# A change to a kernel

A Trainium2 kernel in Tile. Each change is traced through the code before it is run; then its result is given, and at the end why.

## The inputs

From the reference program:

~~~python
D_MODEL = 1024
BATCH = 1
SEQ = 1024
DEPTH = 1
GRID_W = 64
N_HEADS_A = 8
HEAD_DIM = 64
W_ATTN = N_HEADS_A * HEAD_DIM
WIN_H = 8
WIN_W = 16
N_BLOCKS_B = 8
BLOCK_W = 64
W_LRU = N_BLOCKS_B * BLOCK_W
CONV_W = 4
C_LRU = 8.0
SPLITS = (W_ATTN, W_ATTN, W_ATTN, W_ATTN, W_LRU, W_LRU, D_MODEL, D_MODEL)
D_IN = sum(SPLITS)
ALPHA = (2 * DEPTH) ** 0.25
BETA = (8 * DEPTH) ** -0.25
LN_EPS = 1e-5
kernel_name = "hybrid_natten_rglru_deepnorm_encoder"
_drawn_inputs = setup_inputs
def setup_inputs(seed: int = 0) -> dict:
    key = jax.random.key(seed)
    ks = jax.random.split(key, 16)
    f32 = jnp.float32
    D = D_MODEL
    x = jax.random.normal(ks[0], (BATCH, SEQ, D), f32)
    emb_ln_g = 1.0 + 0.01 * jax.random.normal(ks[1], (D,), f32)
    emb_ln_b = 0.01 * jax.random.normal(ks[2], (D,), f32)
    w_in = jax.random.normal(ks[3], (DEPTH, D, D_IN), f32) * D ** -0.5
    rpb = 0.1 * jax.random.normal(ks[4], (DEPTH, N_HEADS_A, 2 * WIN_H - 1, 2 * WIN_W - 1), f32)
    conv_w = jax.random.normal(ks[5], (DEPTH, CONV_W, W_LRU), f32) * CONV_W ** -0.5
    conv_b = 0.01 * jax.random.normal(ks[6], (DEPTH, W_LRU), f32)
    lru_gate_w = jax.random.normal(ks[7], (DEPTH, 2, 2, N_BLOCKS_B, BLOCK_W, BLOCK_W), f32) * BLOCK_W ** -0.5
    lru_gate_b = 0.01 * jax.random.normal(ks[8], (DEPTH, 2, 2, N_BLOCKS_B, BLOCK_W), f32)
    a_c = jax.random.uniform(ks[9], (DEPTH, 2, W_LRU), f32, 0.9, 0.999)
    a_base = a_c ** (1.0 / C_LRU)
    lru_lambda = jnp.log(a_base) - jnp.log1p(-a_base)
    w_branch_attn = jax.random.normal(ks[10], (DEPTH, W_ATTN, D), f32) * (W_ATTN ** -0.5) * BETA
    w_branch_lru = jax.random.normal(ks[11], (DEPTH, W_LRU, D), f32) * (W_LRU ** -0.5) * BETA
    b_merge = 0.01 * jax.random.normal(ks[12], (DEPTH, 2, D), f32)
    w_out = jax.random.normal(ks[13], (DEPTH, D, D), f32) * (D ** -0.5) * BETA
    ln_g = 1.0 + 0.01 * jax.random.normal(ks[14], (DEPTH, D), f32)
    ln_b = 0.01 * jax.random.normal(ks[15], (DEPTH, D), f32)
    return {"x": x, "emb_ln_g": emb_ln_g, "emb_ln_b": emb_ln_b, "w_in": w_in, "rpb": rpb,
            "conv_w": conv_w, "conv_b": conv_b, "lru_gate_w": lru_gate_w, "lru_gate_b": lru_gate_b,
            "lru_lambda": lru_lambda, "w_branch_attn": w_branch_attn, "w_branch_lru": w_branch_lru,
            "b_merge": b_merge, "w_out": w_out, "ln_g": ln_g, "ln_b": ln_b}
def setup_inputs(seed=0):
    import zlib
    import numpy as np
    out = dict(_drawn_inputs(seed))
    spreads = {}
    factors = {'emb_ln_g': 5.257,
     'emb_ln_b': 4.091,
     'rpb': 8.0,
     'conv_b': 5.943,
     'lru_gate_b': 64.0,
     'w_branch_attn': 3.997,
     'b_merge': 35.963,
     'ln_g': 33.115,
     'ln_b': 32.956}
    for name, (base, spread) in spreads.items():
        noise = np.random.default_rng([zlib.crc32(name.encode()), seed]).standard_normal(out[name].shape)
        drawn = base * np.exp(spread * noise) if base else spread * noise
        out[name] = __import__('jax').numpy.asarray(drawn.astype(out[name].dtype))
    for name, factor in factors.items():
        out[name] = (out[name] * factor).astype(out[name].dtype)
    return out
~~~

## The kernel

This version passes the check below. Parts that the changes do not touch are left out, as marked.

~~~python
import math
from contextlib import ExitStack
import concourse.bass as bass
import concourse.tile as tile
from concourse import mybir
from concourse._compat import with_exitstack
from concourse.masks import make_identity
F32 = mybir.dt.float32
F32R = mybir.dt.float32r
AF = mybir.ActivationFunctionType
ALU = mybir.AluOpType
P = 128
S = 1024
D = 1024
NK = D // P
H = 8
DH = 64
GR, GC = 16, 64
NT = S // P
HALF = 512
ALPHA = 2.0 ** 0.25
EPS = 1e-5
C_LRU = 8.0
N_PAIR = 14
LEAD, QKP, POOLED = 2, 6, 4
LATE = 11
WARM = 70
LRU_SLOTS = [(0, 0, 'c'), (1, 0, 0), (2, 0, 1), (2, 1, 'c'), (3, 1, 0), (4, 1, 1), (5, 2, 'c'), (6, 2, 0), (7, 2, 1), (7, 3, 'c'), (9, 3, 0), (10, 3, 1)]
BW0, BW1, BWE = 11 * 32, 12 * 32, 256
BIAS_W = BW0 + BW1 + 2 * BWE
SM_CW, SM_CB, SM_GB, SM_LAM, SM_BM, SM_N = 0, 16, 20, 36, 44, 60
TILES = ([(slice(0, 16), slice(0, 8))]
         + [(slice(8 * r, 8 * r + 8), slice(8 + 16 * j, 24 + 16 * j)) for r in range(2) for j in range(3)]
         + [(slice(0, 16), slice(56, 64))])
def ordered(g, n):
    edge = (0, P) if n == 0 else (3 * P, 4 * P)
    inner = (P, 4 * P) if n == 0 else (0, 3 * P)
    return [(edge, "p (r c) -> p r c", dict(c=8), g[:, :, 0:8] if n == 0 else g[:, :, 56:64]),
            (inner, "p (j r c) -> p j r c", dict(r=8, c=16),
             g[:, 8 * n:8 * n + 8, 8:56].rearrange("p r (j c) -> p j r c", c=16))]
def grid(ap):
    return ap.rearrange("p (r c) -> p r c", c=GC)
@with_exitstack
def encoder_kernel(ctx, tc, x, gb, w_qk, w_v, w_s, w_ba, w_bb, w_gate, smalls, bias, w_out, out):
    nc = tc.nc
    V, A, G, PE, SP = nc.vector, nc.scalar, nc.gpsimd, nc.tensor, nc.sync
    def pool(name, side="left", **kw):
        return tc.alloc_tile_pool(name=name, bufs=1, side=side, reuse_waits="tile", **kw)
    ps = tc.alloc_tile_pool(name="ps", bufs=8, space=bass.MemoryType.PSUM)
    dram = tc.alloc_tile_pool(name="dram", bufs=1, space=bass.MemoryType.DRAM)
# ... lines 51 to 53 left out
    def bank(name):
        return ps.tile([P, HALF], F32, tag="bank", name=name)
    h_d = dram.tile([NT, P, D], F32, name="h_d")
    v_d = dram.tile([GR, GC, H, 2 * DH], F32, name="v_d")
    q_d = dram.tile([4, 2, 2, DH, S], F32, name="q_d")
    k_d = dram.tile([4, 2, P, S], F32, name="k_d")
    za_d = dram.tile([4, P, S], F32, name="za_d")
    zb_d = dram.tile([4, P, S], F32, name="zb_d")
    yb_d = dram.tile([4, P, S], F32, name="yb_d")
    ga_d = dram.tile([NK, P, S], F32, name="ga_d")
    gb_d = dram.tile([NK, P, S], F32, name="gb_d")
    ident = cst.tile([P, P], F32, name="ident")
    make_identity(nc, ident[:])
    eps_t = cst.tile([P, 1], F32, name="eps_t")
    V.memset(eps_t[:], EPS)
    warm = cst.tile([P, 1], F32, name="warm")
    A.activation(warm[:], eps_t[:], AF.Sqrt)
    sm = cst.tile([P, SM_N], F32, name="sm")
    def pair(pl, shape, name, **kw):
        return [pl.tile(shape, F32R, name=f"{name}_{c}", **({**kw, "tag": kw["tag"] + c} if "tag" in kw else kw))
                for c in "hl"]
# ... lines 75 to 78 left out
    blocks = [[B11, B12], [B21, B22]]
    def lo_of(eng, lo, full, hi):
        eng.tensor_tensor(lo, full, hi.bitcast(F32), ALU.subtract)
    def mm3(o, ops, quantum=None, late=False):
        prods = [[(lh, rh), (ll, rh), (lh, rl)] for (lh, ll), (rh, rl) in ops]
        if late:
            prods = [[p[:2] for p in prods], [p[2:] for p in prods]]
            prods = prods[0] + prods[1]
        prods = [p for q in prods for p in q]
        for i, (a, b) in enumerate(prods):
            PE.matmul(o, a, b, start=(i == 0), stop=(i == len(prods) - 1))
            if quantum and i % quantum == quantum - 1:
                yield
    def run(gen):
        for _ in gen:
            pass
    wpl = pool("wpl", "right")
    def plain_w(src, nk, name):
        st = wpl.tile([P, nk, P], F32, tag="ws", bufs=2, name=name + "_s")
        hi, lo = pair(wpl, [P, nk, P], name, tag="w", bufs=2)
        SP.dma_start(st[:], src)
        A.copy(hi[:], st[:])
        lo_of(G, lo[:], st[:], hi[:])
        return hi, lo
    qk_w = {}
    def qk_prep(m):
        if m < 8:
            qk_w[m] = plain_w(w_qk[m], NK, f"wqk{m}")
    ln = pool("ln")
    wv = pair(ln, [P, NK, HALF], "wv")
    gb_t = ln.tile([P, 2, D], F32, name="gb_t")
    def layer_norm(pl, z, g, b, o, name, tmp, pooled=False, parts=1, chunks=2, done=None):
        st = pl.tile([P, 4, 6], F32, tag="st", bufs=3, name=name + "st")
        mv = pl.tile([P, 2], F32, tag="mv", bufs=3, name=name + "mv")
        sd = pl.tile([P, 1], F32, tag="sd", bufs=3, name=name + "sd")
        ve = pl.tile([P, 2], F32, tag="ve", bufs=3, name=name + "ve")
# ... lines 115 to 134 left out
    def layer_norm_last(pl, z, gb, r, dst):
        st = pl.tile([P, 4, 6], F32, name="last_st")
        mv = pl.tile([P, 2], F32, name="last_mv")
        sd, v1, v2 = (pl.tile([P, 1], F32, name=f"last_{c}") for c in range(3))
# ... lines 139 to 146 left out
        cuts = [(c * 256, (c + 1) * 256) for c in range(4)]
# ... lines 148 to 155 left out
    def load_x(i):
        xs[i] = ln.tile([P, D], F32, tag="x", bufs=3, name=f"x{i}")
        if i == 0:
            for c in range(2):
                SP.dma_start(xs[i][:, c * HALF:(c + 1) * HALF], x[i][:, c * HALF:(c + 1) * HALF])
        else:
            SP.dma_start(xs[i][:], x[i])
    def load_wv(c):
        sl = slice(2 * c, 2 * c + 2)
        st = ln.tile([P, 2, HALF], F32, tag="wvs", bufs=4, name=f"wvs{c}")
        SP.dma_start(st[:], w_v[:, sl, :])
        A.copy(wv[0][:, sl, :], st[:])
        lo_of(V if c == 3 else G, wv[1][:, sl, :], st[:], wv[0][:, sl, :])
    zero = ln.tile([P, P], mybir.dt.bfloat16, name="zero")
    G.memset(zero[:], 0.0)
    clock = bank("clock")
    for _ in range(WARM):
# ... lines 173 to 181 left out
    def ln_stage(i):
        if i + 2 < NT:
            load_x(i + 2)
        h = ln.tile([P, D], F32, tag="h", bufs=2, name=f"h{i}")
        layer_norm(ln, xs[i][:], gb_t[:, 0, :], gb_t[:, 1, :], h[:], f"ln{i}", xs[i][:], pooled=i >= POOLED, parts=2 if i < 2 else 1)
        SP.dma_start(h_d[i], h[:])
        ti = slice((i % 4) * P, (i % 4 + 1) * P)
        for kk in range(2):
            tp = bank(f"tp{i}_{kk}")
            for k4 in range(4):
                k = 4 * kk + k4
                PE.transpose(tp[:, k4 * P:(k4 + 1) * P], h[:, k * P:(k + 1) * P], ident[:])
            src = tp[:].rearrange("p (k t) -> p k t", k=4)
            hi, lo = blocks[kk][i // 4]
            A.copy(hi[:, :, ti], src)
            lo_of(V, lo[:, :, ti], src, hi[:, :, ti])
    def v_stage(i):
        ti = slice((i % 4) * P, (i % 4 + 1) * P)
        o = bank(f"v{i}")
        yield from mm3(o[:], [([t[:, k, ti] for t in blocks[kk][i // 4]], [t[:, 4 * kk + k, :] for t in wv])
                              for kk in range(2) for k in range(4)], quantum=12, late=i == 0)
        yield
        vs = ln.tile([P, H, 2, DH], F32R, tag="vs", bufs=2, name=f"vs{i}")
        src = o[:].rearrange("p (h d) -> p h d", d=DH)
        A.copy(vs[:, :, 0, :], src)
        lo_of(V, vs[:, :, 1, :], src, vs[:, :, 0, :])
        rows, cols = TILES[i]
        SP.dma_start(v_d[rows, cols], vs[:].rearrange("p h z d -> p h (z d)").bitcast(F32))
    ln_stage(0)
    for i in range(NT):
        v = v_stage(i)
        next(v)
        if i < LEAD:
            next(v)
            next(v)
        if i + 1 < NT:
            ln_stage(i + 1)
        run(v)
# ... lines 220 to 223 left out
    ht = pool("ht")
    T1 = pair(ht, [P, 4, HALF], "t1")
    T2 = pair(ht, [P, 4, HALF], "t2")
    T3 = pair(ht, [P, 4, HALF], "t3")
    T4 = pair(ht, [P, 4, HALF], "t4")
    def t_stage(k):
        def f(t):
            return t[:, k, :].bitcast(F32)
        t1, t2, tt, tu = (qkp.tile([P, HALF], F32, tag=f"tt{c}", name=f"tt{c}_{k}") for c in range(4))
# ... lines 233 to 242 left out
        for t, (hi, lo) in ((t1, T1), (t2, T2), (tt, T3), (tu, T4)):
# ... lines 244 to 246 left out
    OPS = ("a11", "a12", "s4", "s2", "s1", "s3", "a22")
    s_w = {}
    def s_prep(p):
        if p >= N_PAIR:
            return
        st = [wsp.tile([P, 2, 4, P], F32, tag=f"a{c}", name=f"a{p}_{c}") for c in range(2)]
# ... lines 253 to 255 left out
        s = [wsp.tile([P, 4, P], F32, tag=f"s{c}", name=f"s{p}_{c}") for c in range(4)]
# ... lines 257 to 266 left out
    def s_run(p, consume):
        w = s_w.pop(p)
        def product(a, b):
            o = bank(f"{a}_{p}")
            run(mm3(o[:], [([t[:, k, :] for t in w[a]], [t[:, k, :] for t in b]) for k in range(4)]))
            return o
        u1, u2, u3, u4 = (ev.tile([P, HALF], F32, tag=f"u{c}", name=f"u{c}_{p}") for c in range(1, 5))
# ... lines 274 to 283 left out
    for m in range(8):
# ... lines 285 to 287 left out
        hi, lo = (qkp.tile([P, S], F32R, tag="qk" + c, bufs=2, name=f"qk{c}{m}") for c in "hl")
        for n in range(2):
            o = bank(f"qk{m}_{n}")
            run(mm3(o[:], [([t[:, 4 * kk + k, :] for t in qk_w[m]], [t[:, k, :] for t in blocks[kk][n]])
                           for kk in range(2) for k in range(4)]))
            if m < 4:
                sl = slice(n * HALF, (n + 1) * HALF)
                A.activation(hi[:, sl], o[:], AF.Copy, scale=0.125)
                V.scalar_tensor_tensor(lo[:, sl], o[:], 0.125, hi[:, sl].bitcast(F32), ALU.mult, ALU.subtract)
            else:
                for ((a, b), form, kw, dh), (_, _, _, dl) in zip(ordered(grid(hi[:]), n), ordered(grid(lo[:]), n)):
                    src = o[:, a:b].rearrange(form, **kw)
                    A.copy(dh, src)
                    lo_of(V, dl, src, dh)
        for z, t in enumerate((hi, lo)):
            if m < 4:
                SP.dma_start(q_d[m, :, z], t[:].bitcast(F32))
            else:
                SP.dma_start(k_d[m - 4, z], t[:].bitcast(F32))
        if m % 2 == 0:
            t_stage(m // 2)
# ... lines 309 to 313 left out
    sp = lru.tile([P, 8], F32, name="sp")
    nsp = lru.tile([P, 8], F32, name="nsp")
    t0, t1, t2 = (lru.tile([P, 8], F32, name=f"sp{c}") for c in range(3))
    lam = sm[:, SM_LAM:SM_LAM + 8]
    V.tensor_scalar(t0[:], lam, -1.0, None, ALU.mult)
    V.tensor_tensor(t0[:], lam, t0[:], ALU.min)
    A.activation(t0[:], t0[:], AF.Exp)
# ... lines 321 to 330 left out
    V.scalar_tensor_tensor(t0[:], t2[:], 2.0, t0[:], ALU.mult, ALU.add)
    V.tensor_scalar(sp[:], t0[:], C_LRU, None, ALU.mult)
    V.tensor_scalar(nsp[:], t0[:], -C_LRU, None, ALU.mult)
    ups, ucs, hsum = {}, {}, {}
    def value(name, add, o):
        c = ev.tile([P, HALF], F32, tag="ct", bufs=2, name=name)
        V.tensor_tensor(c[:], add[:], o[:], ALU.add)
        return c[:]
    def take_u(m0):
        for m in (m0, m0 + 1):
            up = lru.tile([P, S + 3], F32, tag="up", bufs=2, name=f"up{m}")
            V.memset(up[:, 0:2], 0.0)
            V.memset(up[:, S + 2:S + 3], 0.0)
            ups[m] = up
        def consume(mi, n, add, o):
            for (a, b), form, kw, dst in ordered(grid(ups[m0 + mi][:, 2:2 + S]), n):
                src = o[:, a:b].rearrange(form, **kw)
                V.tensor_tensor(dst, add[:, a:b].rearrange(form, **kw), src, ALU.add)
        return consume
    def take_z(dst, m0, name):
        def consume(mi, n, add, o):
            c = value(f"{name}c{m0}{mi}{n}", add, o)
            z = ev.tile([P, HALF], F32, tag="z", bufs=3, name=f"{name}{m0}{mi}{n}")
            A.activation(z[:], c, AF.Sigmoid)
            V.tensor_tensor(z[:], z[:], c, ALU.mult)
            SP.dma_start(dst[m0 + mi][:, n * HALF:(n + 1) * HALF], z[:])
        return consume
    def take_g(dst, m0, col, name):
        def consume(mi, n, add, o):
            c = value(f"{name}c{m0}{mi}{n}", add, o)
            z = ev.tile([P, HALF], F32, tag="z", bufs=3, name=f"{name}{m0}{mi}{n}")
            A.activation(z[:], c, AF.Sigmoid, bias=sm[:, col + m0 + mi:col + m0 + mi + 1])
            A.dma_start(dst[m0 + mi][:, n * HALF:(n + 1) * HALF], z[:])
        return consume
    def conv_stage(t):
        up = ups.pop(t)
        uc = lru.tile([P, S], F32, tag="uc", name=f"uc{t}")
# ... lines 368 to 374 left out
        gs = lru.tile([P, 4, P], F32, tag="gs", name=f"gw{t}")
# ... lines 376 to 380 left out
    def gate_stage(t, d):
        uc, u, gw = ucs[t]
        rt, it, at = (lru.tile([P, S], F32, tag=c, name=f"{c}{t}_{d}") for c in "ria")
        wt = lru.tile([P, S], F32, tag="wh", bufs=2, name=f"w{t}_{d}")
        for g, dst in ((0, rt), (1, it)):
# ... lines 386 to 392 left out
        A.activation(at[:], rt[:], AF.Exp, scale=nsp[:, e:e + 1])
        A.activation(wt[:], rt[:], AF.Tanh, scale=sp[:, e:e + 1])
        A.activation(rt[:], at[:], AF.Square)
        V.scalar_tensor_tensor(rt[:], rt[:], 1.0, wt[:], ALU.add, ALU.mult)
        A.activation(rt[:], rt[:], AF.Sqrt)
        first = S - 1 if d else 0
        V.memset(rt[:, first:first + 1], 1.0)
        G.tensor_tensor(it[:], it[:], uc[:], ALU.mult)
        G.tensor_tensor(it[:], it[:], rt[:], ALU.mult)
        st = -1 if d else 1
        V.tensor_tensor_scan(wt[:, ::st], at[:, ::st], it[:, ::st], 0.0, ALU.mult, ALU.add)
        if d == 0:
            hsum[t] = wt
        else:
            h0 = hsum[t]
            for n in range(2):
                hs, zs = (ev.tile([P, HALF], F32, tag="z", bufs=3, name=f"{c}s{t}_{n}") for c in "hz")
                SP.dma_start(zs[:], zb_d[t][:, n * HALF:(n + 1) * HALF])
                for ((a, b), form, kw, x0), (_, _, _, x1) in zip(ordered(grid(wt[:]), n), ordered(grid(h0[:]), n)):
                    V.tensor_tensor(hs[:, a:b].rearrange(form, **kw), x0, x1, ALU.add)
                V.tensor_tensor(hs[:], hs[:], zs[:], ALU.mult)
                SP.dma_start(yb_d[t][:, n * HALF:(n + 1) * HALF], hs[:])
    late = {}
    def late_pools():
        lru.release()
        late["ybp"] = pool("ybp", "right")
        late["wb"] = pool("wb", "right")
        late["yb"] = pair(late["ybp"], [P, 4, S], "yb")
    def yb_stage(t):
        y = late["yb"]
        for n in range(2):
            sl = slice(n * HALF, (n + 1) * HALF)
            ys = late["wb"].tile([P, HALF], F32, tag="ys", bufs=2, name=f"yb{t}_{n}")
            SP.dma_start(ys[:], yb_d[t][:, sl])
            A.copy(y[0][:, t, sl], ys[:])
            lo_of(V, y[1][:, t, sl], ys[:], y[0][:, t, sl])
    takes = [lambda: take_u(0), lambda: take_z(zb_d, 0, "zb"), lambda: take_z(za_d, 0, "za"),
             lambda: take_z(za_d, 2, "za"), lambda: take_u(2), lambda: take_z(zb_d, 2, "zb")]
    takes += [lambda j=j: take_g(ga_d, 2 * j, SM_BM, "ga") for j in range(4)]
    takes += [lambda j=j: take_g(gb_d, 2 * j, SM_BM + 8, "gb") for j in range(4)]
    after = {}
# ... lines 434 to 436 left out
    after[LATE] = after.get(LATE, []) + [late_pools] + [lambda t=t: yb_stage(t) for t in range(4)]
# ... lines 438 to 446 left out
    m = [mp.tile([P, S], F32, name=f"m{j}") for j in range(NK)]
# ... lines 448 to 450 left out
    at0 = pool("at0")
    at1 = pool("at1")
    b_w = {}
    def b_prep(which, j):
        if j >= NK:
            return
        st = wb.tile([P, 4, P], F32, tag="ws", bufs=2, name=f"wb{which}{j}_s")
        hi, lo = pair(wb, [P, 4, P], f"wb{which}{j}", tag="wb", bufs=2)
        SP.dma_start(st[:], (w_ba, w_bb)[which][j])
        A.copy(hi[:], st[:])
        lo_of(G, lo[:], st[:], hi[:])
        b_w[which, j] = hi, lo
    def branch(which, j, y, quantum=None):
# ... lines 464 to 466 left out
        for n in range(2):
            sl = slice(n * HALF, (n + 1) * HALF)
            g = gp.tile([P, HALF], F32, tag="g", bufs=4, name=f"g{which}{j}{n}")
            SP.dma_start(g[:], (ga_d, gb_d)[which][j][:, sl])
            o = bank(f"mb{which}{j}{n}")
            yield from mm3(o[:], [([t[:, k, :] for t in w], [t[:, k, sl] for t in y]) for k in range(4)],
                           quantum=quantum)
            if which == 1:
                V.tensor_tensor(m[j][:, sl], g[:], o[:], ALU.mult)
            else:
                V.tensor_tensor(g[:], g[:], o[:], ALU.mult)
                V.tensor_tensor(m[j][:, sl], m[j][:, sl], g[:], ALU.add)
    def filler():
        for j in range(NK):
            b_prep(1, j + 1)
            yield from branch(1, j, yb, quantum=6)
        b_prep(0, 0)
    fill = filler()
    def quantum(n=1):
        for _ in range(n):
            next(fill, None)
    b_prep(1, 0)
    UNITS, COLS = [], []
    for z in range(2):
        p_int = [[at1.tile([P, 2, GR, 16], F32, name=f"p{z}{r}_{j}") for j in range(3)] for r in range(2)]
        p_edge = [at1.tile([P, GR, 16], F32, name=f"p{z}e{e}") for e in range(2)]
        for j in range(3):
            G.memset(p_int[0][j][:, :, 11:16, :], 0.0)
            G.memset(p_int[1][j][:, :, 0:4, :], 0.0)
        units = [(0, slice(0, 16), slice(0, 16), BWE, BW0 + BW1, p_edge[0][:])]
        for j in range(3):
            for r, (kr0, nr, b0) in enumerate(((0, 11, 0), (4, 12, BW0))):
                units.append((1 + 3 * r + j, slice(kr0, kr0 + nr), slice(16 * j, 16 * j + 32), nr * 32, b0,
                              p_int[r][j][:, :, kr0:kr0 + nr, :]))
        units.append((7, slice(0, 16), slice(48, 64), BWE, BW0 + BW1 + BWE, p_edge[1][:]))
        UNITS.append(units)
        part = {(j, half): [p_int[r][j][:, half] for r in range(2)] for j in range(3) for half in range(2)}
        COLS.append({0: [p_edge[0]] + part[0, 0], 1: part[0, 1] + part[1, 0],
                     3: part[2, 1] + [p_edge[1]], 2: part[1, 1] + part[2, 0]})
    USES = {0: [(0, 0, 384, 0)],
            1: [(0, 0, 256, 128), (1, 256, 512, 0)],
            3: [(2, 0, 384, 0)],
            2: [(1, 0, 256, 0), (2, 256, 512, 0)]}
    LAST = {0: 1, 1: 2, 2: 2}
    CHUNKS = [(cb, rk) for cb in (0, 1, 3, 2) for rk in range(2)]
    heads, vvs = {}, {}
    def load_head(h):
        hp, e = divmod(h, 2)
        q, kh, kl = (at0.tile([P, S], F32R, tag=c, bufs=2, name=f"{c}{h}") for c in ("qs", "kh", "kl"))
        bt = at0.tile([P, BIAS_W], F32, tag="bias", bufs=2, name=f"bias{h}")
        SP.dma_start(q[:].bitcast(F32), q_d[hp, e].rearrange("z d s -> (z d) s"))
        for z, t in enumerate((kh, kl)):
            for y in range(2):
                SP.dma_start(t[64 * y:64 * y + 64, :].bitcast(F32), k_d[hp, z, 64 * e:64 * e + 64, :])
        SP.dma_start(bt[:], bias[h])
        heads[h] = (q, kh, kl, bt)
        if e == 0:
            vvs[hp] = [at0.tile([P, 2, 2, 2 * DH], F32R, tag=f"vv{cb}", name=f"vv{hp}_{cb}") for cb in range(4)]
            for cb in (0, 1, 3, 2):
                for rk in range(2):
                    SP.dma_start(vvs[hp][cb][:, rk].bitcast(F32), v_d[8 * rk:8 * rk + 8, 16 * cb:16 * cb + 16, h:h + 2])
    def score_unit(h, u):
        q, kh, kl, bt = heads[h]
        ti, kr, kc, w, b0, pv = UNITS[h % 2][u]
        lq = q[:, ti * P:(ti + 1) * P]
        o = bank(f"s{h}_{u}")
        PE.matmul(o[:, :w], lq, grid(kh[:])[:, kr, kc], start=True, stop=False)
        PE.matmul(o[:, :w], lq, grid(kl[:])[:, kr, kc], start=False, stop=True)
        s = at0.tile([P, BW1], F32, tag="s", bufs=3, name=f"sc{h}_{u}")
        st = at0.tile([P, 4], F32, tag="sst", bufs=8, name=f"sst{h}_{u}")
        V.tensor_tensor_reduce(s[:, :w], o[:, :w], bt[:, b0:b0 + w], -1.0, 3.0e38, ALU.add, ALU.min,
                               accum_out=st[:, 0:1])
        sv = s[:, :w]
        sv = sv.rearrange("p (r h c) -> p h r c", h=2, c=16) if 0 < ti < 7 else sv.rearrange("p (r c) -> p r c", c=16)
        A.activation(pv, sv, AF.Exp, bias=st[:, 0:1], scale=-1.0, accum_out=st[:, 1:2])
        V.reciprocal(st[:, 2:3], st[:, 1:2])
        (G if 0 < u < 7 and h > 1 else V).tensor_scalar(pv, pv, st[:, 2:3], None, ALU.mult)
    attns = {}
    def head_pv(h):
        hp, e = divmod(h, 2)
        if e == 0:
            attns[hp] = at1.tile([P, S], F32, tag="attn", bufs=2, name=f"attn{hp}")
        attn = attns[hp]
        vv = vvs[hp]
        rows = slice(64 * e, 64 * e + 64)
        acc, pts = {}, {}
        def transposes(c):
            cb, rk = CHUNKS[c]
            cols = COLS[h % 2][cb]
            w = P * len(cols)
            tp = bank(f"pt{h}_{cb}{rk}")
            for n, pt in enumerate(cols):
                PE.transpose(tp[:, n * P:(n + 1) * P], pt[:, 8 * rk:8 * rk + 8, :], ident[:])
            t = pair(at1, [P, HALF], f"pt{h}_{cb}{rk}", tag="pt", bufs=3)
            A.copy(t[0][:, :w], tp[:, :w])
            lo_of(V, t[1][:, :w], tp[:, :w], t[0][:, :w])
            pts[c] = t
        def products(c):
            cb, rk = CHUNKS[c]
            for gi, c0, c1, d0 in USES[cb]:
                new = gi not in acc
                if new:
                    acc[gi] = bank(f"pv{h}_{gi}")
                for z, t in enumerate(pts[c]):
                    PE.matmul(acc[gi][:, d0:d0 + c1 - c0], vv[cb][:, rk, e, :], t[:, c0:c1],
                              start=(new and z == 0), stop=(LAST[gi] == cb and rk == 1 and z == 1))
            for gi in range(3):
                if LAST[gi] == cb and rk == 1:
                    finish(gi)
        def finish(gi):
            o, w = acc[gi], (384, 256, 384)[gi]
            t = at1.tile([64, 384], F32, tag="pvt", bufs=2, name=f"pvt{h}_{gi}")
            A.copy(t[:, :w], o[64:128, :w])
            for c0, c1, g0 in {0: ((0, 256, 0), (256, 384, 512)), 1: ((0, 128, 256), (128, 256, 640)),
                               2: ((0, 128, 384), (128, 384, 768))}[gi]:
                V.tensor_tensor(attn[rows, g0:g0 + c1 - c0], o[0:64, c0:c1], t[:, c0:c1], ALU.add)
        for c in range(10):
            if c < 8:
                transposes(c)
            if c >= 2:
                products(c - 2)
            if c < 8 and h + 1 < H:
                score_unit(h + 1, c)
            if c in (1, 4, 7):
                quantum()
    with tc.high_priority():
        load_head(0)
    quantum(1)
    for u in range(8):
        score_unit(0, u)
    quantum(5)
    for h in range(H):
# ... lines 599 to 601 left out
        if h % 2:
            hp = h // 2
            attn = attns[hp]
            zs = at1.tile([P, S], F32, tag="za", bufs=1, name=f"za{hp}")
            SP.dma_start(zs[:], za_d[hp])
            eng = V if hp == 3 else G
            for n in range(2):
                sl = slice(n * HALF, (n + 1) * HALF)
                eng.tensor_tensor(attn[:, sl], attn[:, sl], zs[:, sl], ALU.mult)
                A.copy(ya[0][:, hp, sl], attn[:, sl])
                lo_of(eng, ya[1][:, hp, sl], attn[:, sl], ya[0][:, hp, sl])
    for _ in fill:
        pass
# ... lines 615 to 619 left out
    def wo_prep(k):
        st = wop.tile([P, D], F32, tag="wos", bufs=2, name=f"wo{k}_s")
        hi, lo = pair(wop, [P, D], f"wo{k}")
        SP.dma_start(st[:], w_out[k * P:(k + 1) * P, :])
        A.copy(hi[:], st[:])
        lo_of(G, lo[:], st[:], hi[:])
        wo.append((hi, lo))
    def m_split(i):
        mt = pair(mtp, [P, NK, P], f"mt{i}", tag="m", bufs=2)
        for j in range(NK):
            src = m[j][:, i * P:(i + 1) * P]
            A.copy(mt[0][:, j, :], src)
            lo_of(V, mt[1][:, j, :], src, mt[0][:, j, :])
        return mt
# ... lines 634 to 639 left out
    def load_res(i):
        if i < NT:
            res[i] = mtp.tile([P, D], F32, tag="res", bufs=3, name=f"res{i}")
            SP.dma_start(res[i][:], h_d[i])
# ... lines 644 to 648 left out
    gb2 = op.tile([P, 2, D], F32, name="gb2")
    for c in range(2):
        SP.dma_start(gb2[:, c, :], gb[2 + c:3 + c, :].partition_broadcast(P))
    for i in range(NT):
# ... lines 653 to 656 left out
        z = op.tile([P, D], F32, tag="z", bufs=2, name=f"z{i}")
        cuts = (0, 512, 1024) if i < NT - 1 else (0, 512, 768, 1024)
        for a, b in zip(cuts, cuts[1:]):
            o = bank(f"o{i}_{a}")
            run(mm3(o[:, :b - a], [([t[:, k, :] for t in mt], [t[:, a:b] for t in wo[k]]) for k in range(NK)]))
            V.scalar_tensor_tensor(z[:, a:b], res[i][:, a:b], ALPHA, o[:, :b - a], ALU.mult, ALU.add)
        r = op.tile([P, D], F32, tag="r", bufs=2, name=f"r{i}")
        if i < NT - 1:
            layer_norm(op, z[:], gb2[:, 0, :], gb2[:, 1, :], r[:], f"lo{i}", z[:])
            SP.dma_start(out[i], r[:])
        else:
            with tc.manual_schedule(engines={V.engine}):
                layer_norm_last(op, z, gb2, r, out[i])
    for pl in (op, mp, wb, late["ybp"], mtp, wop, cst, dram, ps):
        pl.release()
def _bias_layout():
    import numpy as np
    cells = []
    rs = np.clip(np.arange(GR) - 4, 0, GR - 8)
    for r0, k0, nr in ((0, 0, 11), (8, 4, 12)):
        R = r0 + np.arange(8)[:, None, None, None]
        c = np.arange(16)[None, :, None, None]
        kr = k0 + np.arange(nr)[None, None, :, None]
        b = np.arange(32)[None, None, None, :]
        dr, dc = kr - R + 7, b - c + 7
        ok = (kr >= rs[R]) & (kr < rs[R] + 8) & (b >= c) & (b < c + 16)
        cells.append([np.broadcast_to(t, (8, 16, nr, 32)).reshape(P, nr * 32) for t in (dr, dc, ok)])
    for c0, k0 in ((0, 0), (56, 48)):
        R = np.arange(GR)[:, None, None, None]
        c = c0 + np.arange(8)[None, :, None, None]
        kr = np.arange(GR)[None, None, :, None]
        kc = k0 + np.arange(16)[None, None, None, :]
        dr, dc = kr - R + 7, kc - c + 15
        ok = (kr >= rs[R]) & (kr < rs[R] + 8) & (kc >= 0)
        cells.append([np.broadcast_to(t, (GR, 8, GR, 16)).reshape(P, 256) for t in (dr, dc, ok)])
    return [np.concatenate([c[n] for c in cells], axis=1) for n in range(3)]
def kernel(**inputs):
    import numpy as np
    import concourse.bacc as bacc
    from concourse.bass_utils import run_bass_kernel_spmd
    g = {k: np.asarray(v) for k, v in inputs.items()}
    f = np.float32
    w_in = g["w_in"][0]
    tiled = w_in.reshape(NK, P, 40, P).transpose(2, 1, 0, 3)
    branch = [w[0].reshape(4, P, NK, P).transpose(2, 1, 0, 3) for w in (g["w_branch_attn"], g["w_branch_lru"])]
    heads = [16, 20, 12, 14, 18, 22, 24, 26, 28, 30, 32, 34, 36, 38]
    w_s = np.stack([np.stack([np.stack([tiled[m + c][:, 4 * kk:4 * kk + 4] for c in range(2)], axis=1)
                              for kk in range(2)]) for m in heads])
    gates = np.zeros((2, 2, 4, P, P), f)
    gw = g["lru_gate_w"][0].reshape(2, 2, 4, 2, 64, 64)
    gates[:, :, :, :64, :64] = gw[:, :, :, 0]
    gates[:, :, :, 64:, 64:] = gw[:, :, :, 1]
    smalls = np.concatenate([
        g["conv_w"][0].reshape(4, 4, P).transpose(2, 1, 0).reshape(P, 16),
        g["conv_b"][0].reshape(4, P).T,
        g["lru_gate_b"][0].reshape(2, 2, 4, P).transpose(3, 0, 1, 2).reshape(P, 16),
        g["lru_lambda"][0].reshape(2, 4, P).transpose(2, 0, 1).reshape(P, 8),
        g["b_merge"][0].reshape(2, NK, P).transpose(2, 0, 1).reshape(P, 16)], axis=1)
    dr, dc, ok = _bias_layout()
    bias = np.full((H, P, BIAS_W), -1e30, f)
    bias[:, ok] = g["rpb"][0][:, dr[ok], dc[ok]]
    xg = g["x"][0].reshape(GR, GC, D)
    args = {
        "x": np.stack([xg[rows, cols].reshape(P, D) for rows, cols in TILES]),
        "gb": np.stack([g["emb_ln_g"], g["emb_ln_b"], g["ln_g"][0], g["ln_b"][0]]),
        "w_qk": tiled[:8],
        "w_v": w_in[:, 1024:1536].reshape(NK, P, HALF).transpose(1, 0, 2),
        "w_s": w_s,
        "w_ba": branch[0],
        "w_bb": branch[1],
        "w_gate": gates.transpose(2, 3, 0, 1, 4).reshape(4, P, 4, P),
        "smalls": smalls,
        "bias": bias,
        "w_out": g["w_out"][0],
    }
    nc = bacc.Bacc("TRN2", target_bir_lowering=False, num_devices=1, dynamic_dma_scratch_size=1024)
    arrays, aps = {}, []
    for name, a in args.items():
        a = np.ascontiguousarray(a)
        arrays[f"in_{name}_dram"] = a
        aps.append(nc.dram_tensor(f"in_{name}_dram", a.shape, mybir.dt.from_np(a.dtype), kind="ExternalInput").ap())
    o = nc.dram_tensor("out_0_dram", (NT, P, D), F32, kind="ExternalOutput").ap()
    with tile.TileContext(nc, schedule_with_timeline_sim=True) as tc:
        with tc.manual_schedule(engines={nc.tensor.engine}):
            encoder_kernel(tc, *aps, o)
    r = run_bass_kernel_spmd(nc, [arrays], core_ids=[0])
    got = np.asarray(r.results[0]["out_0_dram"])
    res = np.empty((GR, GC, D), f)
    for i, (rows, cols) in enumerate(TILES):
        res[rows, cols] = got[i].reshape(rows.stop - rows.start, cols.stop - cols.start, D)
    return res.reshape(1, S, D)
~~~

## The check

Each version is built for the chip and then run in the instruction-level simulator with its race detector on. The run must end, and the outputs must be finite and agree with the reference within bounds. A version can fail by a data race, a semaphore race, a deadlock, NaN or inf, wrong values, a read of memory that it has not written, or a refusal by the build. The simulator fills memory that was never written with NaN and refuses most reads of bytes that still belong to an earlier tile. Tile gives a tile its slot at its first write; tiles of one tag take their slots in the order in which the code first writes them, while other ready work may be reordered; a deadlock over slots is found when the kernel is built.

## Change 1, to the kernel above

~~~diff
--- before.py
+++ after.py
@@ -24,22 +24,23 @@
 N_PAIR = 14
 LEAD, QKP, POOLED = 2, 6, 4
 LATE = 11
+BLOCKS = (1, 6, 0, 2, 3, 4, 5, 7)
+SCORES = (0, 1, 2, 5, 6, 7, 3, 4)
+PV_LAG = 2
+FILL = (1, 4, 7)
+POOL_T = (1, 2, 3, 4, 5, 6)
+PRE = (1, 5)
 WARM = 70
 LRU_SLOTS = [(0, 0, 'c'), (1, 0, 0), (2, 0, 1), (2, 1, 'c'), (3, 1, 0), (4, 1, 1), (5, 2, 'c'), (6, 2, 0), (7, 2, 1), (7, 3, 'c'), (9, 3, 0), (10, 3, 1)]
-BW0, BW1, BWE = 11 * 32, 12 * 32, 256
-BIAS_W = BW0 + BW1 + 2 * BWE
+BIAS_W = 7 * P
 SM_CW, SM_CB, SM_GB, SM_LAM, SM_BM, SM_N = 0, 16, 20, 36, 44, 60
-TILES = ([(slice(0, 16), slice(0, 8))]
-         + [(slice(8 * r, 8 * r + 8), slice(8 + 16 * j, 24 + 16 * j)) for r in range(2) for j in range(3)]
-         + [(slice(0, 16), slice(56, 64))])
-def ordered(g, n):
-    edge = (0, P) if n == 0 else (3 * P, 4 * P)
-    inner = (P, 4 * P) if n == 0 else (0, 3 * P)
-    return [(edge, "p (r c) -> p r c", dict(c=8), g[:, :, 0:8] if n == 0 else g[:, :, 56:64]),
-            (inner, "p (j r c) -> p j r c", dict(r=8, c=16),
-             g[:, 8 * n:8 * n + 8, 8:56].rearrange("p r (j c) -> p j r c", c=16))]
-def grid(ap):
-    return ap.rearrange("p (r c) -> p r c", c=GC)
+TILES = [(slice(0, GR), slice(8 * i, 8 * i + 8)) for i in range(NT)]
+def near(t):
+    return range(max(t - 1, 0), min(t + 2, NT))
+def tiled(ap, n):
+    return ap[:, n * HALF:(n + 1) * HALF].rearrange("p (j r c) -> p j r c", r=GR, c=8)
+def gridded(ap, n):
+    return ap.rearrange("p (r j c) -> p j r c", r=GR, c=8)[:, 4 * n:4 * n + 4]
 @with_exitstack
 def encoder_kernel(ctx, tc, x, gb, w_qk, w_v, w_s, w_ba, w_bb, w_gate, smalls, bias, w_out, out):
     nc = tc.nc
@@ -54,7 +55,7 @@
     def bank(name):
         return ps.tile([P, HALF], F32, tag="bank", name=name)
     h_d = dram.tile([NT, P, D], F32, name="h_d")
-    v_d = dram.tile([GR, GC, H, 2 * DH], F32, name="v_d")
+    v_d = dram.tile([NT, P, H, 2 * DH], F32, name="v_d")
     q_d = dram.tile([4, 2, 2, DH, S], F32, name="q_d")
     k_d = dram.tile([4, 2, P, S], F32, name="k_d")
     za_d = dram.tile([4, P, S], F32, name="za_d")
@@ -205,8 +206,7 @@
         src = o[:].rearrange("p (h d) -> p h d", d=DH)
         A.copy(vs[:, :, 0, :], src)
         lo_of(V, vs[:, :, 1, :], src, vs[:, :, 0, :])
-        rows, cols = TILES[i]
-        SP.dma_start(v_d[rows, cols], vs[:].rearrange("p h z d -> p h (z d)").bitcast(F32))
+        SP.dma_start(v_d[i], vs[:].rearrange("p h z d -> p h (z d)").bitcast(F32))
     ln_stage(0)
     for i in range(NT):
         v = v_stage(i)
@@ -290,15 +290,13 @@
             o = bank(f"qk{m}_{n}")
             run(mm3(o[:], [([t[:, 4 * kk + k, :] for t in qk_w[m]], [t[:, k, :] for t in blocks[kk][n]])
                            for kk in range(2) for k in range(4)]))
+            sl = slice(n * HALF, (n + 1) * HALF)
             if m < 4:
-                sl = slice(n * HALF, (n + 1) * HALF)
                 A.activation(hi[:, sl], o[:], AF.Copy, scale=0.125)
                 V.scalar_tensor_tensor(lo[:, sl], o[:], 0.125, hi[:, sl].bitcast(F32), ALU.mult, ALU.subtract)
             else:
-                for ((a, b), form, kw, dh), (_, _, _, dl) in zip(ordered(grid(hi[:]), n), ordered(grid(lo[:]), n)):
-                    src = o[:, a:b].rearrange(form, **kw)
-                    A.copy(dh, src)
-                    lo_of(V, dl, src, dh)
+                A.copy(hi[:, sl], o[:])
+                lo_of(V, lo[:, sl], o[:], hi[:, sl])
         for z, t in enumerate((hi, lo)):
             if m < 4:
                 SP.dma_start(q_d[m, :, z], t[:].bitcast(F32))
@@ -343,9 +341,7 @@
             V.memset(up[:, S + 2:S + 3], 0.0)
             ups[m] = up
         def consume(mi, n, add, o):
-            for (a, b), form, kw, dst in ordered(grid(ups[m0 + mi][:, 2:2 + S]), n):
-                src = o[:, a:b].rearrange(form, **kw)
-                V.tensor_tensor(dst, add[:, a:b].rearrange(form, **kw), src, ALU.add)
+            V.tensor_tensor(gridded(ups[m0 + mi][:, 2:2 + S], n), tiled(add[:], 0), tiled(o[:], 0), ALU.add)
         return consume
     def take_z(dst, m0, name):
         def consume(mi, n, add, o):
@@ -408,8 +404,7 @@
             for n in range(2):
                 hs, zs = (ev.tile([P, HALF], F32, tag="z", bufs=3, name=f"{c}s{t}_{n}") for c in "hz")
                 SP.dma_start(zs[:], zb_d[t][:, n * HALF:(n + 1) * HALF])
-                for ((a, b), form, kw, x0), (_, _, _, x1) in zip(ordered(grid(wt[:]), n), ordered(grid(h0[:]), n)):
-                    V.tensor_tensor(hs[:, a:b].rearrange(form, **kw), x0, x1, ALU.add)
+                V.tensor_tensor(tiled(hs[:], 0), gridded(wt[:], n), gridded(h0[:], n), ALU.add)
                 V.tensor_tensor(hs[:], hs[:], zs[:], ALU.mult)
                 SP.dma_start(yb_d[t][:, n * HALF:(n + 1) * HALF], hs[:])
     late = {}
@@ -486,29 +481,12 @@
         for _ in range(n):
             next(fill, None)
     b_prep(1, 0)
-    UNITS, COLS = [], []
+    probs = [[at1.tile([P, P * len(near(t))], F32, name=f"p{z}_{t}") for t in range(NT)] for z in range(2)]
+    pt13, pt46 = (pair(at1, [P, HALF], f"pt{b}") for b in (13, 46))
     for z in range(2):
-        p_int = [[at1.tile([P, 2, GR, 16], F32, name=f"p{z}{r}_{j}") for j in range(3)] for r in range(2)]
-        p_edge = [at1.tile([P, GR, 16], F32, name=f"p{z}e{e}") for e in range(2)]
-        for j in range(3):
-            G.memset(p_int[0][j][:, :, 11:16, :], 0.0)
-            G.memset(p_int[1][j][:, :, 0:4, :], 0.0)
-        units = [(0, slice(0, 16), slice(0, 16), BWE, BW0 + BW1, p_edge[0][:])]
-        for j in range(3):
-            for r, (kr0, nr, b0) in enumerate(((0, 11, 0), (4, 12, BW0))):
-                units.append((1 + 3 * r + j, slice(kr0, kr0 + nr), slice(16 * j, 16 * j + 32), nr * 32, b0,
-                              p_int[r][j][:, :, kr0:kr0 + nr, :]))
-        units.append((7, slice(0, 16), slice(48, 64), BWE, BW0 + BW1 + BWE, p_edge[1][:]))
-        UNITS.append(units)
-        part = {(j, half): [p_int[r][j][:, half] for r in range(2)] for j in range(3) for half in range(2)}
-        COLS.append({0: [p_edge[0]] + part[0, 0], 1: part[0, 1] + part[1, 0],
-                     3: part[2, 1] + [p_edge[1]], 2: part[1, 1] + part[2, 0]})
-    USES = {0: [(0, 0, 384, 0)],
-            1: [(0, 0, 256, 128), (1, 256, 512, 0)],
-            3: [(2, 0, 384, 0)],
-            2: [(1, 0, 256, 0), (2, 256, 512, 0)]}
-    LAST = {0: 1, 1: 2, 2: 2}
-    CHUNKS = [(cb, rk) for cb in (0, 1, 3, 2) for rk in range(2)]
+        G.memset(pt13[z][:, 3 * P:].bitcast(F32), 0.0)
+        G.memset(pt46[z][:, :P].bitcast(F32), 0.0)
+    wide = {1: pt13, 3: pt13, 4: pt46, 6: pt46}
     heads, vvs = {}, {}
     def load_head(h):
         hp, e = divmod(h, 2)
@@ -521,26 +499,27 @@
         SP.dma_start(bt[:], bias[h])
         heads[h] = (q, kh, kl, bt)
         if e == 0:
-            vvs[hp] = [at0.tile([P, 2, 2, 2 * DH], F32R, tag=f"vv{cb}", name=f"vv{hp}_{cb}") for cb in range(4)]
-            for cb in (0, 1, 3, 2):
-                for rk in range(2):
-                    SP.dma_start(vvs[hp][cb][:, rk].bitcast(F32), v_d[8 * rk:8 * rk + 8, 16 * cb:16 * cb + 16, h:h + 2])
-    def score_unit(h, u):
+            vvs[hp] = [at0.tile([P, 2, 2, 2 * DH], F32R, tag=f"vv{c}", name=f"vv{hp}_{c}") for c in range(4)]
+            for c in range(4):
+                SP.dma_start(vvs[hp][c][:].bitcast(F32),
+                             v_d[2 * c:2 * c + 2, :, h:h + 2].rearrange("t p h d -> p t h d"))
+    def score_unit(h, t):
         q, kh, kl, bt = heads[h]
-        ti, kr, kc, w, b0, pv = UNITS[h % 2][u]
-        lq = q[:, ti * P:(ti + 1) * P]
-        o = bank(f"s{h}_{u}")
-        PE.matmul(o[:, :w], lq, grid(kh[:])[:, kr, kc], start=True, stop=False)
-        PE.matmul(o[:, :w], lq, grid(kl[:])[:, kr, kc], start=False, stop=True)
-        s = at0.tile([P, BW1], F32, tag="s", bufs=3, name=f"sc{h}_{u}")
-        st = at0.tile([P, 4], F32, tag="sst", bufs=8, name=f"sst{h}_{u}")
+        keys = slice(near(t).start * P, near(t).stop * P)
+        w = P * len(near(t))
+        b0 = 0 if t == 0 else 5 * P if t == NT - 1 else 2 * P
+        lq = q[:, t * P:(t + 1) * P]
+        o = bank(f"s{h}_{t}")
+        PE.matmul(o[:, :w], lq, kh[:, keys], start=True, stop=False)
+        PE.matmul(o[:, :w], lq, kl[:, keys], start=False, stop=True)
+        s = at0.tile([P, 3 * P], F32, tag="s", bufs=3, name=f"sc{h}_{t}")
+        st = at0.tile([P, 4], F32, tag="sst", bufs=8, name=f"sst{h}_{t}")
         V.tensor_tensor_reduce(s[:, :w], o[:, :w], bt[:, b0:b0 + w], -1.0, 3.0e38, ALU.add, ALU.min,
                                accum_out=st[:, 0:1])
-        sv = s[:, :w]
-        sv = sv.rearrange("p (r h c) -> p h r c", h=2, c=16) if 0 < ti < 7 else sv.rearrange("p (r c) -> p r c", c=16)
-        A.activation(pv, sv, AF.Exp, bias=st[:, 0:1], scale=-1.0, accum_out=st[:, 1:2])
+        pv = probs[h % 2][t][:]
+        A.activation(pv, s[:, :w], AF.Exp, bias=st[:, 0:1], scale=-1.0, accum_out=st[:, 1:2])
         V.reciprocal(st[:, 2:3], st[:, 1:2])
-        (G if 0 < u < 7 and h > 1 else V).tensor_scalar(pv, pv, st[:, 2:3], None, ALU.mult)
+        (G if t in POOL_T and h > 1 else V).tensor_scalar(pv, pv, st[:, 2:3], None, ALU.mult)
     attns = {}
     def head_pv(h):
         hp, e = divmod(h, 2)
@@ -550,51 +529,54 @@
         vv = vvs[hp]
         rows = slice(64 * e, 64 * e + 64)
         acc, pts = {}, {}
-        def transposes(c):
-            cb, rk = CHUNKS[c]
-            cols = COLS[h % 2][cb]
-            w = P * len(cols)
-            tp = bank(f"pt{h}_{cb}{rk}")
-            for n, pt in enumerate(cols):
-                PE.transpose(tp[:, n * P:(n + 1) * P], pt[:, 8 * rk:8 * rk + 8, :], ident[:])
-            t = pair(at1, [P, HALF], f"pt{h}_{cb}{rk}", tag="pt", bufs=3)
-            A.copy(t[0][:, :w], tp[:, :w])
-            lo_of(V, t[1][:, :w], tp[:, :w], t[0][:, :w])
-            pts[c] = t
-        def products(c):
-            cb, rk = CHUNKS[c]
-            for gi, c0, c1, d0 in USES[cb]:
-                new = gi not in acc
-                if new:
-                    acc[gi] = bank(f"pv{h}_{gi}")
-                for z, t in enumerate(pts[c]):
-                    PE.matmul(acc[gi][:, d0:d0 + c1 - c0], vv[cb][:, rk, e, :], t[:, c0:c1],
-                              start=(new and z == 0), stop=(LAST[gi] == cb and rk == 1 and z == 1))
-            for gi in range(3):
-                if LAST[gi] == cb and rk == 1:
-                    finish(gi)
-        def finish(gi):
-            o, w = acc[gi], (384, 256, 384)[gi]
-            t = at1.tile([64, 384], F32, tag="pvt", bufs=2, name=f"pvt{h}_{gi}")
-            A.copy(t[:, :w], o[64:128, :w])
-            for c0, c1, g0 in {0: ((0, 256, 0), (256, 384, 512)), 1: ((0, 128, 256), (128, 256, 640)),
-                               2: ((0, 128, 384), (128, 384, 768))}[gi]:
-                V.tensor_tensor(attn[rows, g0:g0 + c1 - c0], o[0:64, c0:c1], t[:, c0:c1], ALU.add)
-        for c in range(10):
-            if c < 8:
-                transposes(c)
-            if c >= 2:
-                products(c - 2)
-            if c < 8 and h + 1 < H:
-                score_unit(h + 1, c)
-            if c in (1, 4, 7):
+        def transposes(b):
+            w = P * len(near(b))
+            tp = bank(f"pt{h}_{b}")
+            for n, t in enumerate(near(b)):
+                z = near(t).index(b)
+                PE.transpose(tp[:, n * P:(n + 1) * P], probs[h % 2][t][:, z * P:(z + 1) * P], ident[:])
+            a = P if b in (4, 6) else 0
+            pt = wide[b] if b in wide else pair(at1, [P, 3 * P], f"pt{h}_{b}", tag="pt", bufs=3)
+            A.copy(pt[0][:, a:a + w], tp[:, :w])
+            lo_of(V, pt[1][:, a:a + w], tp[:, :w], pt[0][:, a:a + w])
+            pts[b] = pt
+        def products(b):
+            lo, hi = P * near(b).start, P * near(b).stop
+            for z, pt in enumerate(pts[b]):
+                if b in (1, 6) and z == 0:
+                    cuts = [(b // 4, 0, 0, HALF)]
+                elif b in (3, 4):
+                    cuts = [(0, 256, 0, 256), (1, 0, 256, 256)]
+                else:
+                    cuts = [(b // 4, lo % HALF, P if b == 6 else 0, hi - lo)]
+                for g, d, a, w in cuts:
+                    new = g not in acc
+                    if new:
+                        acc[g] = bank(f"pv{h}_{g}")
+                    PE.matmul(acc[g][:, d:d + w], vv[b // 2][:, b % 2, e, :], pt[:, a:a + w],
+                              start=new, stop=(z == 1 and b == (4, 7)[g]))
+            if b in (4, 7):
+                finish(b // 7)
+        def finish(g):
+            o, sl = acc[g], slice(g * HALF, (g + 1) * HALF)
+            t = at1.tile([64, HALF], F32, tag="pvt", bufs=2, name=f"pvt{h}_{g}")
+            A.copy(t[:], o[64:128, :])
+            V.tensor_tensor(attn[rows, sl], o[0:64, :], t[:], ALU.add)
+        for c in range(NT + PV_LAG):
+            if c < NT:
+                transposes(BLOCKS[c])
+            if c >= PV_LAG:
+                products(BLOCKS[c - PV_LAG])
+            if c < NT and h + 1 < H:
+                score_unit(h + 1, SCORES[c])
+            if c in FILL:
                 quantum()
     with tc.high_priority():
         load_head(0)
-    quantum(1)
-    for u in range(8):
-        score_unit(0, u)
-    quantum(5)
+    quantum(PRE[0])
+    for t in SCORES:
+        score_unit(0, t)
+    quantum(PRE[1])
     for h in range(H):
         if h + 1 < H:
             load_head(h + 1)
@@ -673,22 +655,16 @@
     import numpy as np
     cells = []
     rs = np.clip(np.arange(GR) - 4, 0, GR - 8)
-    for r0, k0, nr in ((0, 0, 11), (8, 4, 12)):
-        R = r0 + np.arange(8)[:, None, None, None]
-        c = np.arange(16)[None, :, None, None]
-        kr = k0 + np.arange(nr)[None, None, :, None]
-        b = np.arange(32)[None, None, None, :]
-        dr, dc = kr - R + 7, b - c + 7
-        ok = (kr >= rs[R]) & (kr < rs[R] + 8) & (b >= c) & (b < c + 16)
-        cells.append([np.broadcast_to(t, (8, 16, nr, 32)).reshape(P, nr * 32) for t in (dr, dc, ok)])
-    for c0, k0 in ((0, 0), (56, 48)):
-        R = np.arange(GR)[:, None, None, None]
-        c = c0 + np.arange(8)[None, :, None, None]
-        kr = np.arange(GR)[None, None, :, None]
-        kc = k0 + np.arange(16)[None, None, None, :]
-        dr, dc = kr - R + 7, kc - c + 15
-        ok = (kr >= rs[R]) & (kr < rs[R] + 8) & (kc >= 0)
-        cells.append([np.broadcast_to(t, (GR, 8, GR, 16)).reshape(P, 256) for t in (dr, dc, ok)])
+    R = np.arange(GR)[:, None, None, None, None]
+    c = np.arange(8)[None, :, None, None, None]
+    kr = np.arange(GR)[None, None, None, :, None]
+    for c0, cs, blocks in ((0, 0, (0, 1)), (8, None, (0, 1, 2)), (56, 48, (6, 7))):
+        kc = 8 * np.array(blocks)[None, None, :, None, None] + np.arange(8)
+        first = c0 + c - 8 if cs is None else cs
+        dr, dc = kr - R + 7, kc - (c0 + c) + 15
+        ok = (kr >= rs[R]) & (kr < rs[R] + 8) & (kc >= first) & (kc < first + 16)
+        shape = (GR, 8, len(blocks), GR, 8)
+        cells.append([np.broadcast_to(t, shape).reshape(P, -1) for t in (dr, dc, ok)])
     return [np.concatenate([c[n] for c in cells], axis=1) for n in range(3)]
 def kernel(**inputs):
     import numpy as np
@@ -697,10 +673,10 @@
     g = {k: np.asarray(v) for k, v in inputs.items()}
     f = np.float32
     w_in = g["w_in"][0]
-    tiled = w_in.reshape(NK, P, 40, P).transpose(2, 1, 0, 3)
+    wt = w_in.reshape(NK, P, 40, P).transpose(2, 1, 0, 3)
     branch = [w[0].reshape(4, P, NK, P).transpose(2, 1, 0, 3) for w in (g["w_branch_attn"], g["w_branch_lru"])]
     heads = [16, 20, 12, 14, 18, 22, 24, 26, 28, 30, 32, 34, 36, 38]
-    w_s = np.stack([np.stack([np.stack([tiled[m + c][:, 4 * kk:4 * kk + 4] for c in range(2)], axis=1)
+    w_s = np.stack([np.stack([np.stack([wt[m + c][:, 4 * kk:4 * kk + 4] for c in range(2)], axis=1)
                               for kk in range(2)]) for m in heads])
     gates = np.zeros((2, 2, 4, P, P), f)
     gw = g["lru_gate_w"][0].reshape(2, 2, 4, 2, 64, 64)
@@ -719,7 +695,7 @@
     args = {
         "x": np.stack([xg[rows, cols].reshape(P, D) for rows, cols in TILES]),
         "gb": np.stack([g["emb_ln_g"], g["emb_ln_b"], g["ln_g"][0], g["ln_b"][0]]),
-        "w_qk": tiled[:8],
+        "w_qk": wt[:8],
         "w_v": w_in[:, 1024:1536].reshape(NK, P, HALF).transpose(1, 0, 2),
         "w_s": w_s,
         "w_ba": branch[0],
~~~

### Trace

1. The hunks, in order.
- Constants: `BIAS_W = 7 * P`; `TILES` become eight column strips of 16 rows by 8 columns; new helpers `near`, `tiled`, `gridded`; `ordered` and `grid` go.
- `v_d` becomes `[NT, P, H, 2 * DH]`; `v_stage` stores to `v_d[i]`.
- The k projection stores tile order instead of grid order.
- `take_u`'s `consume` and the `hs` sum in `gate_stage` use `tiled` and `gridded`.
- `probs`, `pt13` and `pt46` replace `p_int`, `p_edge`, `UNITS` and `COLS`; two zero memsets per split half.
- `vv` loads, `score_unit`, `transposes`, `products` and `finish` are rewritten; two PV accumulators instead of three.
- `_bias_layout` is rewritten; host `tiled` is renamed `wt`.

2. Token order. `x` is stacked from `TILES`, so tile t holds columns 8t..8t+7 with token index r*8+c. The q, k and `w_s` projections put tile i at columns `(i % 4) * P` of half n = i//4, so their `[P, HALF]` PSUM results are ordered (j r c), with j = 4 tiles, r = 16, c = 8. The scan and convolution in the LRU branch need raster order (r, column), which is the job of the `ordered`/`gridded` conversion.

3. Can `tiled` and `gridded` pair up? `tiled(o[:], 0)` is `ap[:, 0:512].rearrange("p (j r c) -> p j r c", r=GR, c=8)`. With r=16 and c=8, j=4, so the shape is [128, 4, 16, 8], or 512 elements per partition.
`gridded` is `ap.rearrange("p (r j c) -> p r j c", r=GR, c=8)[:, 4 * n:4 * n + 4]`. With 1024 elements, r=16, j=8, c=8: the view is [128, 16, 8, 8]. The output order is p r j c, not p j r c, so the slice on axis 1 takes four rows r, not four tiles j. The result is [128, 4, 8, 8], or 256 elements.

4. The first use, by hand. `take_u(0)`, n = 0: `V.tensor_tensor(gridded(ups[m0 + mi][:, 2:2 + S], n), tiled(add[:], 0), tiled(o[:], 0), ALU.add)`. The destination is [128, 4, 8, 8], while both inputs are [128, 4, 16, 8]. At n = 1 the destination is rows 4..7, again 256 elements against 512. No dimension of size 1 is there to broadcast, and the third dimension reads 8 against 16.
An elementwise add has one result per input element, so this operand set is not a legal instruction. The Trainium skill says that a Vector program must write exactly the count that the destination pattern promises. The mismatch is visible in static shapes while the kernel is traced.

5. Would a later line mend it? `ups[m]` is otherwise written only by the two pad memsets, columns 0:2 and S+2. Were the instruction somehow accepted with 256 outputs, rows 8..15 of `up` would stay unwritten for the convolution, whose body is left out. So even an accepted form is wrong.
The second use, `V.tensor_tensor(tiled(hs[:], 0), gridded(wt[:], n), gridded(h0[:], n), ALU.add)`, has the inverse mismatch: 512 outputs from 256-element inputs. Both are traced on every build, since `takes` starts with `take_u(0)` and gate stages run for each t.

6. Scores. `keys` covers `near(t)`: t=0 gives 0:256, t=3 gives 256:640, t=7 gives 768:1024. w is 256, 384 and 256, within a bank. `b0` is 0, 256 or 640; 640+256 = 896 = `BIAS_W`. Bias cells are (R, c, block, kr, kc), which matches query order r*8+c and key order block, r, c. The interior window start `c0 + c - 8` is 0..7 inside three blocks, the end at most 23; dc = kc - col + 15. This agrees with the old `b - c + 7`. The bias is sound.

7. PV accumulation. Does the start flag wipe a partial sum? Block 1, z=0 writes all 512 columns of group 0 with `start=new`; `pt13` columns 384:512 are zero from the memset. Block 6, z=0 does the same for group 1, with `pt46` columns 0:128 zero. Afterwards start is False. Block 3 puts tiles 2, 3 into group 0 at 256 and tiles 4, zero into group 1 at 0; block 4 puts zero, 3 and 4, 5. Block 0 writes 0:256, block 2 128:512, block 5 0:384, block 7 256:512. Group 0 stops at block 4 and group 1 at block 7, matching `BLOCKS`. One `first_mm` per bank, covering the bank, closes it.

8. Reuse of `pt13` and `pt46`. Block 1 is transposed at c=0 and consumed at c=2; block 3 overwrites at c=4 and is consumed at c=6. Blocks 6 and 4: c=1, 3, then 5, 7. The copies touch 0:384 or 128:512 only, so the zeros survive. Rotating `pt` pairs (blocks 0, 2, 5, 7) have at most two outstanding against three slots. `probs` is double-buffered by head parity and fully written by the Exp.

9. V path. `v_d[i]` takes [128, 8, 128] from `vs`; the load rearranges [2, 128, 2, 128] to [128, 2, 2, 128], the tile's shape. `vv[b // 2][:, b % 2, e, :]` selects block b. `v_stage` fills all eight tiles.

10. Space in `at1`, bytes per partition. Old probabilities 28672, pt 12288, pvt 3072: 44032. New probs 22528, `pt13`/`pt46` 8192, pt 9216, pvt 4096: 44032. `at0` shrinks with `bias`. No overflow arises.

11. Weighing. Attention, bias, PSUM and space all close. The one fault is `gridded`: its view keeps r before j and slices rows, so both Vector adds in the LRU path have 256 against 512 elements. It is met on every schedule, while the instructions are being created. The forecast is that the build refuses the kernel at the first `take_u` add; an accepted build would instead leave rows 8..15 of `up` unwritten, a less likely course.

Verdict before the run: the build refuses it (chance of passing: 3 in 100).

### Result

The version passed the check.

## Why change 1 passed

A near version was refused by the build:

~~~text
ValueError: Not enough space for pool "at1" with 63 kb per partition, max_allocated=0 in MemoryType.SB. There was 58.28125 kb per partition left
  Pool allocated at kernel.py:49
  line 716, in kernel: encoder_kernel(tc, *aps, o)
  line 652, in encoder_kernel: pl.release()
~~~

From that version to this one:

~~~diff
--- before.py
+++ after.py
@@ -25,6 +25,6 @@
 LEAD, QKP, POOLED = 2, 6, 4
 LATE = 11
-BLOCKS = (1, 0, 2, 6, 3, 4, 5, 7)
-SCORES = (0, 1, 2, 3, 5, 6, 7, 4)
+BLOCKS = (1, 6, 0, 2, 3, 4, 5, 7)
+SCORES = (0, 1, 2, 5, 6, 7, 3, 4)
 PV_LAG = 2
 FILL = (1, 4, 7)
@@ -483,8 +483,9 @@
     b_prep(1, 0)
     probs = [[at1.tile([P, P * len(near(t))], F32, name=f"p{z}_{t}") for t in range(NT)] for z in range(2)]
-    wide = {b: pair(at1, [P, HALF], f"pt{b}") for b in (1, 3, 4, 6)}
-    for b, (hi, lo) in wide.items():
-        for t in (hi, lo):
-            G.memset((t[:, 3 * P:] if b < 4 else t[:, :P]).bitcast(F32), 0.0)
+    pt13, pt46 = (pair(at1, [P, HALF], f"pt{b}") for b in (13, 46))
+    for z in range(2):
+        G.memset(pt13[z][:, 3 * P:].bitcast(F32), 0.0)
+        G.memset(pt46[z][:, :P].bitcast(F32), 0.0)
+    wide = {1: pt13, 3: pt13, 4: pt46, 6: pt46}
     heads, vvs = {}, {}
     def load_head(h):
~~~

Attention memory is the tight place. Per partition, `probs` takes 22528 bytes, `pt13` and `pt46` 8192, three rotating `pt` pairs 9216, `pvt` 4096, `attn` 8192 and `za` 4096. That is 56320 bytes, or 55 KiB.

The near version gave blocks 1, 3, 4 and 6 a pair each. That adds 8192 bytes, making exactly the 63 kb that the message names against 58.28125 kb left. `wide = {1: pt13, 3: pt13, 4: pt46, 6: pt46}` keeps the pool within that space.

Sharing is safe with the new `BLOCKS`. Block 6 is transposed at c=1 and multiplied at c=3, before block 4 overwrites `pt46` at c=5; blocks 1 and 3 follow the same pattern at 0, 2, 4 and 6. With the near version's `BLOCKS`, block 6 would be multiplied at c=5, where the code calls `transposes` for block 4 first (not run).

The copies leave the zeroed strips alone. The first product of each group can therefore write the whole bank with start set, and all later ones accumulate, which is the order that the Trainium skill's PSUM page gives for an accumulation chain.

The raster conversion holds because both views are [128, 4, 16, 8].

On a chip. No chip run of this version is shown, and a pass in the simulator leaves that open.

The trace in hindsight. Step 3 went wrong. It gives the `gridded` view as "p r j c" and has the slice take four rows. The pattern in the diff has to be read as "p (r j c) -> p j r c": axis 1 is then the tile index, and `[:, 4 * n:4 * n + 4]` takes four tiles of 16 by 8, 512 elements, matching `tiled`. A row-first view could not have passed, since rows 8..15 of `up` would stay unwritten. The axis order was not checked against the printed pattern or against the old `ordered`, which also put j before r.

Steps 4 and 5 rest on that misreading and fall with it, as does the ranking in step 11; the passing version has neither mismatch.

Steps 7 and 8 close the accumulation and sharing risks correctly. Step 10's equal 44032-byte subtotals are right; it omits `attn` and `za`, which the change leaves as they were, so its comparison with the passing kernel holds, though it forms no total against the room left.

To carry over. When tiles are merged to fit a pool, add up the pool in bytes and check, trip by trip, that each shared tile's last product precedes its next overwrite. Before declaring a shape mismatch, reread the rearrange pattern's output order character by character.
